# A change to a kernel

A Trainium2 kernel in raw Bass. Each change is traced through the code before it is run; then its result is given, and at the end why.

## The inputs

From the reference program:

~~~python
D_MODEL = 1024
BATCH = 1
SEQ = 512
DEPTH = 1
ATTN_HEADS = 8
HEAD_DIM = 64
ATTN_WIDTH = ATTN_HEADS * HEAD_DIM
CONV_GROUPS = 8
CONV_CH = D_MODEL - ATTN_WIDTH
MIX_WIDTH = ATTN_WIDTH + CONV_CH
IN_COLS = 3 * ATTN_WIDTH + 2 * CONV_CH
CONV_KERNEL = 31
MOBA_BLOCK = 256
MOBA_TOPK = 3
Q_CHUNK = 128
NUM_BUCKETS = 32
MAX_DISTANCE = 128
D_FF = -(-8 * D_MODEL // (3 * 256)) * 256
RMS_EPS = 1e-6
LN_EPS = 1e-5
NEG_INF = -1e30
ATTN_SCALE = HEAD_DIM ** -0.5
DEPTH_2 = 2
ROT_DIM = HEAD_DIM // 4
ROPE_THETA = 500000.0
Q_BLOCK = 128
EPS = 1e-6
FOX_HEADS = D_MODEL // (2 * HEAD_DIM)
FOX_WIDTH = FOX_HEADS * HEAD_DIM
FOX_FGATE_BIAS = 3.0
DIFF_V_DIM = 2 * HEAD_DIM
DIFF_HEADS = D_MODEL // (2 * DIFF_V_DIM)
DIFF_WIDTH = DIFF_HEADS * DIFF_V_DIM
DSA_HEADS = D_MODEL // (2 * HEAD_DIM)
DSA_NOPE = HEAD_DIM - ROT_DIM
DSA_WIDTH = DSA_HEADS * HEAD_DIM
DSA_KV_RANK = 128
IDX_HEADS = 4
IDX_DIM = 64
IDX_TOPK_MAX = 256
SB_HEADS = D_MODEL // (2 * HEAD_DIM)
D_FF_2 = 2816
def setup_inputs(seed=0):
    out = dict(first_inputs(seed))
    for name, value in second_inputs(seed + 1).items():
        if name != "x":
            out[name + "_2"] = value
    return out
def setup_inputs(seed=0):
    import zlib
    import numpy as np
    out = dict(_drawn_inputs(seed))
    spreads = {}
    factors = {'mix_norm_g': 3.44,
     'conv_ln_g': 2.782,
     'ffn_norm_g': 3.068,
     'ffn_norm_2': 2.965,
     'final_norm_2': 8.077,
     'ev_fgate_b_2': 26.624,
     'ev_subln_2': 4.281,
     'od_kv_norm_2': 8.0,
     'ffn_conv_b_2': 2.908}
    for name, (base, spread) in spreads.items():
        noise = np.random.default_rng([zlib.crc32(name.encode()), seed]).standard_normal(out[name].shape)
        drawn = base * np.exp(spread * noise) if base else spread * noise
        out[name] = __import__('jax').numpy.asarray(drawn.astype(out[name].dtype))
    for name, factor in factors.items():
        out[name] = (out[name] * factor).astype(out[name].dtype)
    return out
~~~

## The kernel

This version passes the check below. Parts that the changes do not touch are left out, as marked.

~~~python
from contextlib import ExitStack
import math
import numpy as np
import concourse.bass as bass
from concourse import mybir
F32 = mybir.dt.float32
F32R = mybir.dt.float32r
BF16 = mybir.dt.bfloat16
I32 = mybir.dt.int32
ALU = mybir.AluOpType
ACT = mybir.ActivationFunctionType
AX = mybir.AxisListType
P = 128
S = 512
D = 1024
DC = D // P
HD = 64
HEADS = 8
FF = 2816
FC = FF // P
QT = S // P
TAPS = 31
PADL = TAPS - 1
RANK = 128
IDXH = 4
# ... lines 26 to 57 left out
FILL, LOWS = {}, {}
_f = _l = 0
for _name, _h, _k in FILLS:
    FILL[_name], LOWS[_name] = _f, _l
# ... lines 62 to 67 left out
def bank_free():
    free = {}
    for name, k in PHASES:
        for j in range(4 if name.startswith("down") else k):
# ... lines 72 to 74 left out
            elif name == "in1":
                free[o] = ("glu", j + 1) if j < 4 else ("qkv", j - 3)
            elif name in ("in2", "in3"):
# ... lines 78 to 84 left out
def plan_units():
    units, n, m, k = {1: [], 2: [], 3: []}, 0, 0, 0
    for group, (t, kind, p) in enumerate((t, kind, p) for t, kind in KINDS for p in range(4)):
        m = 0 if p == 0 else m
        for qt in range(QT):
            u = Unit()
            u.t, u.kind, u.p, u.qt, u.w = t, kind, p, qt, P * (qt + 1)
            u.n, u.m, u.group, u.first, u.last = n, m, group, qt == 0, qt == QT - 1
            n, m, k = n + 1, m + 1, k + (kind != "sb")
# ... lines 94 to 96 left out
KINDS = ((1, "moba"), (2, "fox"), (2, "diff"), (3, "sb"), (3, "dsa"))
# ... lines 98 to 101 left out
SEMS = (
    "consts", "x_in", "x_in2", "pos_in", "bias_in", "rows_out", "bias_out", "fg_out", "nc_in",
    "whi", "wlo", "slab",
    "sq", "sums", "root", "rstd", "u",
    "ahi", "alo", "x",
    "acc", "afree", "evg", "ev",
    "lin", "fconv", "fstep", "silu", "h", "hhi", "hlo",
    "pad", "glu_g", "glu", "taps", "ln_sum", "ln_act", "ln_dve", "brow_mm", "brow_ev", "masks",
# ... lines 110 to 117 stand in the diff
def build(nc, weights, vectors, x_in, positions, bias_rows, buckets, uk, uv,
          squares, ramp, out):
    ctx = ExitStack()
    decay_dram = nc.dram_tensor("decay_rows_scratch", (HEADS, S), F32, kind="Internal").ap()
    rows_dram = nc.dram_tensor("bias_rows_scratch", (HEADS, 640), F32, kind="Internal").ap()
    with ctx:
        def sb(name, shape, dt=F32):
            return ctx.enter_context(nc.sbuf_tensor(name, shape, dt))
        sb("to_kilobyte", [P, 224])
        xT = sb("xT", [P, DC, S])
        a_hi = sb("a_hi", [P, DC, S], F32R)
        a_lo = sb("a_lo", [P, DC, S], F32R)
        raw = sb("raw", [P, 2, 2048])
        w_hi = sb("w_hi", [P, 2, 2048], F32R)
        w_lo = sb("w_lo", [P, 2, 2048], F32R)
        tmp = sb("tmp", [P, 6, S])
        cosT = sb("cosT", [P, S])
        sinT = sb("sinT", [P, S])
        vec = sb("vec", [P, NCOL])
        sq_f = sb("sq_f", [P, 3, P])
        causal = sb("causal", [P, 520], BF16)
        ident_b = sb("ident_b", [P, P], BF16)
        small = sb("small", [P, 16])
        stat = sb("stat", [P, 8, 4])
        sb("to_kilobyte2", [P, 208])
        ones, ident, rotm = sq_f[:, 0, :], sq_f[:, 1, :], sq_f[:, 2, :]
# ... lines 144 to 146 left out
        def area(*wanted):
            with ExitStack() as here:
                return [here.enter_context(nc.sbuf_tensor(n, s, d)) for n, s, d in wanted]
        h_hi, h_lo = area(("h_hi", [P, FC, S], F32R), ("h_lo", [P, FC, S], F32R))
        common = [("ring", [P, 8, S], F32), ("pT", [P, 4, S], F32)]
        ring1, pT1, qk1, v1, bias_t, cu, cacc, brow, bb, oh = area(
            *[(n + "1", s, d) for n, s, d in common],
            ("qk1", [P, 8, S], F32), ("v1", [P, QT, 512], F32), ("bias_t", [P, HEADS, S], F32),
            ("cu", [P, 4, PADL + S], F32), ("cacc", [P, 4, S], F32), ("brow", [HEADS, 640], F32),
            ("bb", [33, HEADS], F32), ("oh", [33, 640], F32))
        ring2, pT2, qk2, v2, ncb, cq_t = area(
# ... lines 158 to 168 stand in the diff
        PT = {1: pT1, 2: pT2, 3: pT3}
        QK = {1: qk1, 2: qk2, 3: qk3}
# ... lines 171 to 176 stand in the diff
            return RING[u.t][:, (2 * u.n + lane) % 8, 0:u.w]
        def lane_scores(u, lane):
            return ps[:, 2 * (u.n % 2) + lane, 0:u.w]
        def lanes_of(u):
            return (0,) if u.kind == "diff" else (0, 1)
        sem = {name: ctx.enter_context(nc.semaphore("s_" + name)) for name in SEMS}
# ... lines 183 to 204 left out
        def _(pool):
            def wait(name, value):
                pool.wait_ge(sem[name], value)
            pool.dma_start(ring1[:, 0:2, :].rearrange("p a b -> p (a b)")[:, 0:520], ramp
                           ).then_inc(sem["pos_in"], 16)
            pool.dma_start(tmp[:, 4, :].bitcast(I32), positions.to_broadcast([P, S])).then_inc(sem["pos_in"], 16)
# ... lines 211 to 215 left out
            for h in range(HEADS):
                mirrored = bass.AP(tensor=rows_dram.tensor, offset=h * 640, ap=[[1, P], [1, S]])
                pool.dma_start(bias_t[:, h, :], mirrored).then_inc(sem["bias_out"], 16)
            def add_squares(k):
                for c in range(1, DC):
# ... lines 221 to 223 left out
                    nc.gpsimd.tensor_tensor(tmp[:, 3, :], tmp[:, 0, :] if c == 1 else tmp[:, 3, :],
                                            tmp[:, c % 2, :], ALU.add).then_inc(sem["acc"], 1)
# ... lines 226 to 229 left out
            for h in range(HEADS):
                row = bass.AP(tensor=decay_dram.tensor, offset=h * S, ap=[[0, P], [1, S]])
# ... lines 232 to 234 left out
            for u in runs_of(2)[0]:
# ... lines 236 to 238 left out
                for lane in range(2):
                    h = 2 * u.p + lane
                    nc.gpsimd.tensor_scalar(tmp[:, a + lane, 0:u.w], ncb[:, h, 0:u.w],
                                            cq_t[:, u.qt, h:h + 1], None, ALU.add).then_inc(sem["age"], 1)
# ... lines 243 to 248 left out
            pool.dma_start(wuk[:, :, :], uk).then_inc(sem["l3_in"], 16)
            pool.dma_start(wuv[:, :], uv).then_inc(sem["l3_in"], 16)
            add_squares(6)
        @block.tensor
        def _(pe):
            def wait(name, value):
                pe.wait_ge(sem[name], value)
# ... lines 256 to 259 left out
            def feature_major(slot, bank, hi, lo, k0, nk, start, stop, fill=None, halves=(0, 1), at=0):
                for k in range(nk):
                    if fill is not None:
                        fill(k0 + k)
                    for half in halves:
                        c = (at + k) * 256 + half * P
                        wh, wl = w_hi[:, slot, c:c + P], w_lo[:, slot, c:c + P]
                        dst = ps[:, bank + half, :]
                        pe.matmul(dst, wh, hi[:, k0 + k, :], start=start and k == 0, stop=False)
                        pe.matmul(dst, wh, lo[:, k0 + k, :], start=False, stop=False)
                        last = pe.matmul(dst, wl, hi[:, k0 + k, :], start=False,
                                         stop=stop and k == nk - 1)
                return last
            def token_major(slot, bank):
                for t in range(QT):
                    dst = ps[:, bank + t // 2, (t % 2) * 256:(t % 2) * 256 + 256]
                    for k in range(DC):
# ... lines 277 to 280 left out
                        last = pe.matmul(dst, al, w_hi[:, slot, c:c + 256], start=False, stop=k == DC - 1)
# ... lines 282 to 284 left out
            def project(name, j, fill=None, halves=(0, 1), tokens=False):
                n, o = BASE[name] + j, PAIR[name] + j
                slab_waits(n, o)
                bank = 2 * (o % 2)
                if tokens:
                    last = token_major(n % 2, bank)
                else:
                    last = feature_major(n % 2, bank, a_hi, a_lo, 0, DC, True, True, fill, halves)
                last.then_inc(sem["slab"], 1)
# ... lines 294 to 296 left out
            def last_out(name):
                n, o = BASE[name] + 3, PAIR[name] + 3
                slab_waits(n, o)
                for k in range(DC):
                    last = feature_major(n % 2, 2 * (o % 2), a_hi, a_lo, k, 1, k == 0, k == DC - 1, at=k)
                    last.then_inc(sem["afree" if k < DC - 1 else "slab"], 1)
# ... lines 303 to 306 left out
            def out_half(name, j, k0, fill=lambda k: None):
# ... lines 308 to 310 left out
                for k in range(k0, k0 + 4):
                    fill(k)
                    for half in range(2):
                        c = k * 256 + half * P
                        wh, wl = w_hi[:, n % 2, c:c + P], w_lo[:, n % 2, c:c + P]
                        dst = ps[:, 2 * (o % 2) + half, :]
                        pe.matmul(dst, wh, a_hi[:, k, :], start=k == 0, stop=False)
                        pe.matmul(dst, wh, a_lo[:, k, :], start=False, stop=False)
                        last = pe.matmul(dst, wl, a_hi[:, k, :], start=False, stop=k == DC - 1)
                if k0:
                    last.then_inc(sem["slab"], 1)
            def out_proj(name, fill):
                wait("oev", UNITS[int(fill[-1])][-1].group + 1)
                wait("alo", LOWS[fill] + (4 if fill != "att3" else 0))
                for j in range(3):
                    project(name, j)
                last_out(name)
            def ffn_up(name, norm, k):
                project(name, 0, in_fill(norm))
                late_sum(k)
                project(name, 1)
                free, value = BANK_FREE[PAIR[name]]
                with pe.Fori(0, FC // 2 - 1) as i:
                    for j in range(2):
# ... lines 335 to 338 left out
                        feature_major(n % 2, 2 * (o % 2), a_hi, a_lo, 0, DC, True, True
# ... lines 340 to 360 left out
                    wait("rope_t", r - 1)
                pe.matmul(ps[:, BT + r % 2, :], rotm, QK[t][:, chunk, :], start=True,
                          stop=True).then_inc(sem["rot"], 1)
            def scores(u):
# ... lines 365 to 382 stand in the diff
                    for lane in range(2):
                        pe.matmul(lane_scores(u, lane)[:, u.w - P:u.w], ident_b[:, :], causal[:, 385:513],
                                  start=False, stop=True).then_inc(sem["sc"], 1)
            def turn(u):
                for lane in lanes_of(u):
                    diff = u.kind == "diff"
                    wait("pr", 2 * u.n + (2 if diff else lane + 1))
                    if u.n >= 1:
                        wait("pt", 2 * (u.n - 1) + (2 if diff else lane + 1))
                    e = lane_ring(u, lane)
                    for b in range(u.qt + 1):
                        m = pe.transpose(ps[:, BT + lane, b * P:(b + 1) * P], e[:, b * P:(b + 1) * P], ident)
                    m.then_inc(sem["tr"], 2 if diff else 1)
# ... lines 396 to 431 stand in the diff
                    if i + AHEAD < n:
# ... lines 433 to 440 stand in the diff
                        h = run[i - 3].p
                        wait("df_sq", h + 1)
                        if h:
                            wait("df_ln", h)
# ... lines 445 to 449 left out
            for j in range(10):
                project("in1", j, in_fill("norm0") if j == 0 else None, tokens=j >= 8)
# ... lines 452 to 462 left out
            wait("oev", UNITS[1][-1].group + 1)
# ... lines 464 to 471 left out
            project("out1", 2)
# ... lines 473 to 478 left out
            pe.matmul(ps[:, 6, 0:2], sq_f[0:HD, 0, :], small[0:HD, 0:2], start=True,
                      stop=True).then_inc(sem["lam_mm"], 1)
            project("in2", 0, in_fill("norm3"), halves=(0,))
            for j in range(1, 6):
                project("in2", j)
            wait("fg_dve", 4)
            for t in range(QT):
# ... lines 486 to 488 left out
            for j in range(6, 10):
                project("in2", j, tokens=j >= 9)
# ... lines 491 to 493 left out
            for j in range(10, 13):
                project("in2", j, tokens=True)
# ... lines 496 to 498 left out
            for run in runs_of(2):
                attend(run)
# ... lines 501 to 503 left out
            def latent():
                wait("kv_sq", 1)
                pe.matmul(ps[:, 6, :], ones, tmp[:, 2, :], start=True, stop=True).then_inc(sem["kv_sum"], 1)
            def index_logits():
                for b in range(1, QT):
                    for h in range(IDXH):
                        g = (b - 1) * IDXH + h
                        if g >= 2:
                            wait("lg_relu", g - 1)
                        f = slice(HD * (h % 2), HD * (h % 2) + HD)
                        pe.matmul(ps[:, 6 + g % 2, 0:P * (b + 1)], qk3[f, 2 + h // 2, b * P:(b + 1) * P],
                                  qk3[f, 1, 0:P * (b + 1)], start=True, stop=True).then_inc(sem["lg_mm"], 1)
            project("in3", 0, in_fill("norm5"))
            project("in3", 1)
            wait("qkv", QKV["in3"] + 1)
            for t in range(QT):
                m = pe.transpose(ps[:, 7, t * P:(t + 1) * P], qk3[:, 0, t * P:(t + 1) * P], ident)
            m.then_inc(sem["iw_tr"], 1)
            rotate(3, 8, 0)
            rotate(3, 9, 1)
            project("in3", 2, halves=(0,))
# ... lines 525 to 527 left out
            project("in3", 3)
            latent()
            wait("rope", 12)
            wait("kv_root", 1)
            wait("iw_ev", 1)
            index_logits()
            project("in3", 4)
# ... lines 535 to 560 stand in the diff
            ffn_down("down3", 2, 7)
        @block.scalar
        def _(act):
            A = nc.scalar
            def wait(name, value):
                act.wait_ge(sem[name], value)
            def split(n):
# ... lines 568 to 572 left out
                A.copy(w_hi[:, n % 2, :], raw[:, n % 2, :]).then_inc(sem["whi"], 1)
            def squares_of(k, c):
# ... lines 575 to 580 left out
                elif c >= 2:
# ... lines 582 to 589 left out
            def parts(name, a):
                for c in range(DC):
                    wait("u", DC * a + c + 1)
                    A.copy(a_hi[:, c, :], tmp[:, 2 + c % 2, :]).then_inc(sem["ahi"], 1)
# ... lines 594 to 602 left out
            def high(name, k, c):
# ... lines 604 to 608 left out
                A.activation(a_hi[:, c, :], xT[:, c, :], ACT.Copy, scale=col("gain", DC * k + c)
                             ).then_inc(sem["ahi"], 1)
# ... lines 611 to 622 left out
            def ffn_first():
                with act.Fori(0, FC // 2) as i:
                    act.preload_act_table_set("silu_and_others")
                    for j in range(2):
# ... lines 627 to 629 left out
                        A.copy(w_hi[:, n % 2, :], raw[:, n % 2, :]).then_inc(sem["whi"], 1)
# ... lines 631 to 633 left out
                        A.copy(h_hi[:, i * 2 + j, :], tmp[:, 3 + j, :]).then_inc(sem["hhi"], 1)
            def ffn_conv(name, f):
                cols = COL["ffn2" if f == 1 else "ffn3"]
                with act.Fori(0, FC // 2) as i:
                    act.preload_act_table_set("silu_and_others")
                    for j in range(2):
# ... lines 640 to 642 left out
                        A.copy(w_hi[:, n % 2, :], raw[:, n % 2, :]).then_inc(sem["whi"], 1)
# ... lines 644 to 657 left out
                        A.copy(h_hi[:, i * 2 + j, :], tmp[:, 3 + j, :]).then_inc(sem["hhi"], 1)
# ... lines 659 to 665 left out
            def sticks(u):
                for lane in range(2):
# ... lines 668 to 670 left out
                    A.activation(tmp[:, (2 * u.m + lane) % 6, 0:u.w], lane_scores(u, lane), ACT.Sigmoid, scale=-1.0
# ... lines 672 to 674 left out
                for lane in range(2):
                    A.activation(lane_ring(u, lane), lane_scores(u, lane), ACT.Sigmoid).then_inc(sem["taken"], 1)
            def move(u):
                if u.n >= 2:
                    wait("pv", u.n - 1)
                for lane in lanes_of(u):
                    diff = u.kind == "diff"
                    wait("tr", 2 * u.n + (2 if diff else lane + 1))
                    A.copy(PT[u.t][:, (2 * u.n + lane) % 4, 0:u.w], ps[:, BT + lane, 0:u.w]
                           ).then_inc(sem["pt"], 2 if diff else 1)
            def out_chunk(u):
                return (4 if u.kind in ("diff", "sb") else 0) + u.p
            def attend(run):
                n, kind = len(run), run[0].kind
                ends = {i: u for i, u in enumerate(run) if u.last}
                for i in range(-AHEAD, n + 6):
                    a = i + AHEAD
                    if a < n:
                        if kind == "sb":
                            sticks(run[a])
                        else:
# ... lines 696 to 702 stand in the diff
                    if kind == "diff":
                        if i - 2 in ends:
                            u = ends[i - 2]
                            wait("pv", u.n + 1)
                            if u.p:
                                wait("df_sum", u.p)
                            A.activation(tmp[:, 0, :], ps[:, BO + u.group % 2, :], ACT.Square
                                         ).then_inc(sem["df_sq"], 1)
                        if i - 4 in ends:
                            u = ends[i - 4]
# ... lines 713 to 716 left out
                            if u.p:
                                wait("oev", u.group)
                            A.activation(tmp[:, 2, :], tmp[:, 1, :], ACT.Exp, scale=-0.5
                                         ).then_inc(sem["df_root"], 1)
                        if i - 6 in ends:
# ... lines 722 to 738 stand in the diff
            act.wait_ge(sem["consts"], 32)
            wait("rope_dve", 1)
            root(0)
            split(0)
# ... lines 743 to 750 left out
            for j in range(10):
# ... lines 752 to 760 left out
                if j >= 4:
# ... lines 762 to 766 left out
                    else:
                        A.copy(v1[:, :, 256 * (j - 8):256 * (j - 7)], bank.rearrange(
# ... lines 769 to 779 left out
            for c in range(4):
# ... lines 781 to 784 left out
                A.copy(a_hi[:, 4 + c, :], tmp[:, c, :]).then_inc(sem["ahi"], 1)
# ... lines 786 to 806 left out
            for run in runs_of(2):
                attend(run)
# ... lines 809 to 813 left out
            for j in range(11):
                split(BASE["in3"] + j + 2)
                if j == 2:
                    wait("qkv", QKV["in3"] + 3)
                    A.activation(tmp[:, 2, :], ckv[:, :], ACT.Square).then_inc(sem["kv_sq"], 1)
                if j == 3:
                    wait("kv_sum", 1)
                    A.activation(tmp[:, 4, :], ps[:, 6, :], ACT.Sqrt, bias=col("eps"), scale=1.0 / RANK
                                 ).then_inc(sem["kv_root"], 1)
                    for g in range(12):
                        b = 1 + g // IDXH
                        wait("lg_mm", g + 1)
                        if g >= 2:
# ... lines 827 to 840 stand in the diff
            out_phase("down3", 7)
            root(7)
        @block.vector
        def _(dve):
            Vv = nc.vector
            def wait(name, value):
                dve.wait_ge(sem[name], value)
            def split(n):
# ... lines 849 to 851 left out
                Vv.tensor_tensor(w_lo[:, n % 2, :], raw[:, n % 2, :], w_hi[:, n % 2, :].bitcast(F32),
                                 ALU.subtract).then_inc(sem["wlo"], 1)
            def low(c, src, n):
                wait("ahi", n)
                Vv.tensor_tensor(a_lo[:, c, :], src, a_hi[:, c, :].bitcast(F32), ALU.subtract
                                 ).then_inc(sem["alo"], 1)
            def normed(k, name, a):
                wait("rstd", k + 1)
                for c in range(DC + 1):
# ... lines 861 to 866 left out
                    if c:
                        low(c - 1, tmp[:, 2 + (c - 1) % 2, :], FILL[name] + c)
# ... lines 869 to 874 left out
            def out_phase(name):
                per = 3 if name.startswith("down") else 1
                for p in range(4):
                    for t in range(per):
                        n = BASE[name] + per * p + t
                        if t == per - 1:
                            wait("slab", n + 1)
                            bank = 2 * ((PAIR[name] + p) % 2)
                            for half in range(2):
                                c = 2 * p + half
                                Vv.tensor_tensor(xT[:, c, :], xT[:, c, :], ps[:, bank + half, :], ALU.add
                                                 ).then_inc(sem["x"], 1)
                        split(n + 2)
            def low_x(name, k, c):
                wait("ahi", FILL[name] + c + 1)
                Vv.scalar_tensor_tensor(out=a_lo[:, c, :], in0=xT[:, c, :], scalar=col("gain", DC * k + c),
                                        in1=a_hi[:, c, :].bitcast(F32), op0=ALU.mult, op1=ALU.subtract
                                        ).then_inc(sem["alo"], 1)
            def add_x(name, p):
                wait("slab", BASE[name] + p + 1)
                for half in range(2):
                    c = 2 * p + half
                    Vv.tensor_tensor(xT[:, c, :], xT[:, c, :], ps[:, 2 * ((PAIR[name] + p) % 2) + half, :],
                                     ALU.add).then_inc(sem["x"], 1)
# ... lines 899 to 914 left out
            def ffn_first():
                with dve.Fori(0, FC // 2) as i:
                    for j in range(2):
# ... lines 918 to 921 left out
                        Vv.tensor_tensor(w_lo[:, n % 2, :], raw[:, n % 2, :], w_hi[:, n % 2, :].bitcast(F32),
                                         ALU.subtract).then_inc(sem["wlo"], 1)
# ... lines 924 to 931 left out
            def h_low(i, f, j):
                dve.wait_ge(sem["hhi"], i * 2 + (FC * f + j + 1))
                Vv.tensor_tensor(h_lo[:, i * 2 + j, :], tmp[:, 3 + j, :], h_hi[:, i * 2 + j, :].bitcast(F32),
                                 ALU.subtract).then_inc(sem["hlo"], 1)
            def ffn_conv(name, f):
                cols = COL["ffn2" if f == 1 else "ffn3"]
                with dve.Fori(0, FC // 2) as i:
                    for j in range(2):
# ... lines 940 to 946 left out
                        Vv.tensor_tensor(w_lo[:, n % 2, :], raw[:, n % 2, :], w_hi[:, n % 2, :].bitcast(F32),
                                         ALU.subtract).then_inc(sem["wlo"], 1)
                        for tap in (1, 0):
                            for g in (1, 0):
# ... lines 951 to 957 left out
                                step = Vv.scalar_tensor_tensor(out=to, in0=tmp[:, g, 0:S - lag], scalar=w, in1=to,
                                                               op0=ALU.mult, op1=ALU.add)
# ... lines 960 to 973 left out
            def taps(count):
                for _ in range(count):
# ... lines 976 to 979 left out
                    src = cu[:, c, j:j + S]
                    if j == 0:
                        wait("glu", c + 1)
                        Vv.tensor_scalar(cacc[:, c, :], src, col("conv_w", c * TAPS), col("conv_b", c),
                                         ALU.mult, ALU.add).then_inc(sem["taps"], 1)
                    else:
                        wait("taps", latest[c])
                        Vv.scalar_tensor_tensor(out=cacc[:, c, :], in0=src, scalar=col("conv_w", c * TAPS + j),
                                                in1=cacc[:, c, :], op0=ALU.mult, op1=ALU.add
# ... lines 989 to 991 left out
            def move_features(name, j, dst, scale, halves=2):
# ... lines 993 to 995 left out
                Vv.tensor_scalar(dst, ps[:, bank:bank + halves, :], scale, None, ALU.mult
# ... lines 997 to 1003 left out
            def rope(t, r, chunk):
# ... lines 1005 to 1011 left out
                Vv.tensor_tensor(x, x, sc, ALU.add).then_inc(sem["rope"], 1)
            def taken(u):
                if u.n >= 4:
                    wait("tr", 2 * (u.n - 4) + 2)
                for lane in range(2):
                    h = 2 * u.p + lane
                    slot = (2 * u.n + lane) % 8
                    dst, src = lane_ring(u, lane), lane_scores(u, lane)
                    wait("sc", 2 * u.n + lane + 1)
                    if u.kind == "moba":
                        mask = bias_t[:, h, 0:u.w][:, ::-1]
                    elif u.kind == "fox":
                        wait("dec", u.m + 1)
                        mask = tmp[:, (2 * u.m + lane) % 4, 0:u.w]
# ... lines 1026 to 1031 stand in the diff
            def sb_left(u):
                t = [tmp[:, (2 * u.m + lane) % 6, 0:u.w] for lane in range(2)]
                for lane in range(2):
                    wait("sb_act", 2 * u.m + lane + 1)
                    back = t[lane][:, ::-1]
# ... lines 1037 to 1042 left out
            def factors(u):
# ... lines 1044 to 1047 left out
                if u.kind != "diff":
# ... lines 1049 to 1056 left out
                Vv.scalar_tensor_tensor(out=e, in0=e, scalar=stat[:, a, 2:3], in1=e2, op0=ALU.mult,
                                        op1=ALU.add).then_inc(sem["pr"], 2)
            fills = {"att1": 0, "att2": 0, "att3": 0}
            def attend(run, spare=lambda: None):
                n, kind = len(run), run[0].kind
                ends = {i: u for i, u in enumerate(run) if u.last}
                name = f"att{run[0].t}"
                for i in range(-AHEAD, n + 6):
                    a = i + AHEAD
                    if a < n and kind != "sb":
                        taken(run[a])
                    if 0 <= a - 1 < n:
                        if kind == "sb":
                            sb_left(run[a - 1])
                        else:
# ... lines 1072 to 1078 stand in the diff
                        wait("ahi", FILL[name] + fills[name])
                        Vv.tensor_tensor(a_lo[:, c, :], ps[:, BO + u.group % 2, :],
                                         a_hi[:, c, :].bitcast(F32), ALU.subtract).then_inc(sem["oev"], 1)
                    if kind == "diff" and i - 5 in ends:
                        u = ends[i - 5]
                        wait("df_root", u.p + 1)
                        if u.p:
                            wait("alo", LOWS[name] + u.p)
                        Vv.scalar_tensor_tensor(out=tmp[:, 3, :], in0=ps[:, BO + u.group % 2, :],
                                                scalar=small[:, 6:7], in1=tmp[:, 2, :], op0=ALU.mult,
                                                op1=ALU.mult).then_inc(sem["oev"], 1)
                    if kind == "diff" and i - 6 in ends:
# ... lines 1091 to 1108 stand in the diff
                           ).then_inc(sem["masks"], 1)
            Vv.tensor_copy(ident_b[:, :], ident)
            wait("masks", 1)
            Vv.memset(cu[:, :, 0:PADL], 0.0).then_inc(sem["pad"], 1)
            n_rope = 0
# ... lines 1114 to 1124 left out
            rope_step(Vv.tensor_scalar(turns, ang, 1.0 / (2 * math.pi), MAGIC, ALU.mult, ALU.add))
            wait("rope_dve", 3)
            Vv.tensor_scalar(turns, turns, MAGIC, None, ALU.subtract).then_inc(sem["pad"], 1)
            wait("pad", 2)
            for part, value in enumerate(TWO_PI):
                rope_step(Vv.scalar_tensor_tensor(out=ang, in0=turns, scalar=-value, in1=ang,
                                                  op0=ALU.mult, op1=ALU.add))
# ... lines 1132 to 1135 left out
            for j in range(10):
                o = PAIR["in1"] + j
                if j < 4:
                    wait("glu_g", j + 1)
                    Vv.tensor_tensor(cu[:, j, PADL:PADL + S], ps[:, 2 * (o % 2), :], tmp[:, 0, :], ALU.mult
# ... lines 1141 to 1155 left out
            for c in range(4):
                Vv.scalar_tensor_tensor(out=cacc[:, c, :], in0=ps[:, BT, :], scalar=-1.0 / 512,
                                        in1=cacc[:, c, :], op0=ALU.mult, op1=ALU.add).then_inc(sem["ln_dve"], 1)
# ... lines 1159 to 1162 left out
            for c in range(4):
                low(4 + c, tmp[:, c, :], FILL["att1"] + 5 + c)
# ... lines 1165 to 1169 left out
            lam = vec[0:HD, COL["lam"]:COL["lam"] + 4]
            Vv.tensor_tensor(small[0:HD, 0:2], lam[:, 0:2], lam[:, 2:4], ALU.mult).then_inc(sem["lam_dve"], 1)
            wait("lam_act", 1)
            Vv.tensor_tensor(small[:, 4:5], small[:, 3:4], small[:, 2:3], ALU.subtract).then_inc(sem["lam_dve"], 1)
            wait("lam_dve", 2)
            Vv.tensor_scalar(small[:, 5:6], small[:, 4:5], -LAM_INIT, None, ALU.add)
            Vv.tensor_scalar(small[:, 6:7], col("subln"), 1.0 - LAM_INIT, None, ALU.mult).then_inc(sem["lam_dve"], 1)
            wait("lam_dve", 3)
            for j in range(13):
# ... lines 1179 to 1192 left out
                if j == 1:
                    wait("fg_act", 3)
                    Vv.tensor_tensor(fg[:, 2, :], fg[:, 2, :], fg[:, 1, :], ALU.subtract).then_inc(sem["fg_dve"], 1)
# ... lines 1196 to 1215 left out
            def top_rounds(count):
                for _ in range(count):
# ... lines 1218 to 1220 left out
                    for b in range(3):
                        if r:
                            wait("topr", 3 * (r - 1) + b + 1)
                        Vv.max(max8[:, b, :], score[:, b, 0:P * (b + 2)]).then_inc(sem["top8"], 1)
                    for b in range(3):
                        wait("top8", 3 * r + b + 1)
                        Vv.match_replace(score[:, b, 0:P * (b + 2)], max8[:, b, :], score[:, b, 0:P * (b + 2)],
                                         TAKEN).then_inc(sem["topr"], 1)
                    done_top[0] += 1
            def index_scores():
                wait("iw_tr", 1)
                Vv.tensor_scalar(iwq[:, :, :], ps[:, 7, :].rearrange("p (t f) -> p t f", f=P)[:, :, 32:36],
                                 IDXH ** -0.5, None, ALU.mult).then_inc(sem["iw_ev"], 1)
                for b in range(3):
                    Vv.memset(score[:, b, 0:P * (b + 1)], 0.0)
                    Vv.tensor_copy(score[:, b, P * (b + 1):P * (b + 2)], tri_b).then_inc(sem["score"], 1)
            def add_heads():
                wait("iw_ev", 1)
                for g in range(12):
                    b, h = g // IDXH, g % IDXH
                    wait("lg_relu", g + 1)
                    wait("score", 3 + g)
                    dst = score[:, b, 0:P * (b + 2)]
                    Vv.scalar_tensor_tensor(out=dst, in0=tmp[:, g % 2, 0:P * (b + 2)],
                                            scalar=iwq[:, b + 1, h:h + 1], in1=dst, op0=ALU.mult,
                                            op1=ALU.add).then_inc(sem["score"], 1)
            for j in range(11):
                if j == 0:
                    move_features("in3", 0, qk3[:, 0:2, :], 1.0)
                elif j == 1:
                    move_features("in3", 1, qk3[:, 2:4, :], 1.0)
                elif j == 2:
                    move_features("in3", 2, ckv[:, :].unsqueeze(1), 1.0, halves=1)
                elif j < 9:
                    move_features("in3", j, qk3[:, 2 * (j - 3) + 4:2 * (j - 3) + 6, :],
                                  1.0 if j >= 7 else SCALE)
                else:
                    move_tokens("in3", j, v3, 256 * (j - 9))
                split(BASE["in3"] + j + 2)
                if j == 1:
# ... lines 1261 to 1263 left out
                    Vv.tensor_scalar(qk3[:, 0, :], qk3[:, 0, :], col("rope_rows"), None, ALU.mult
                                     ).then_inc(sem["kv_dve"], 1)
# ... lines 1266 to 1269 left out
                if j == 3:
                    wait("kv_root", 1)
                    Vv.reciprocal(tmp[:, 5, :], tmp[:, 4, :]).then_inc(sem["pad"], 1)
                    wait("pad", 3)
                    Vv.scalar_tensor_tensor(out=ckv[:, :], in0=ckv[:, :], scalar=col("kv_norm"),
                                            in1=tmp[:, 5, :], op0=ALU.mult, op1=ALU.mult
                                            ).then_inc(sem["kv_dve"], 1)
                    add_heads()
                if j == 4:
                    rope(3, 12, 4)
                    rope(3, 13, 5)
                if j == 5:
                    rope(3, 14, 6)
# ... lines 1283 to 1288 stand in the diff
            Vv.tensor_copy(selm[:, 0, 0:P], tri_b).then_inc(sem["selm"], 1)
# ... lines 1290 to 1298 stand in the diff
            out_phase("down3")
            normed_residual(7)
def bucket_rows():
    dist = np.arange(640) - 127
# ... lines 1303 to 1315 left out
def slabs(w, columns):
# ... lines 1317 to 1319 left out
    for cols in columns:
        cols = np.concatenate([cols, np.full(256 - len(cols), -1)]).astype(np.int64)
        out.append(w[:, cols].reshape(K // P, P, 256).transpose(1, 0, 2))
    return out
def pack_weights(w_in, w_out, w_gate, w_up, w_down, ev_in, ev_out, od_in, od_out, ffn_in, ffn_out):
# ... lines 1325 to 1349 left out
    ckv, ckr, ciq, ciw, cik, sq = 512, 640, 656, 912, 916, 980
    res += slabs(od_in, [
        np.concatenate([r(ckr, 16), none(16), r(ciw, 4), none(28), r(ckr, 16), none(48), r(cik, 64), r(cik, 64)]),
        r(ciq, 256), r(ckv, 128), r(0, 256), r(256, 256)] + [r(sq + 256 * j, 256) for j in range(6)])
# ... lines 1354 to 1356 left out
    return np.stack(res).reshape(len(res), P, 2048)
def pack_vectors(gains, conv_w, conv_b, ln_g, ln_b, ffn_w, ffn_b, subln, kv_norm, fgate_b, lams):
# ... lines 1359 to 1361 left out
    put("gain", np.concatenate([g.reshape(DC, P).T for g in gains], axis=1))
    put("conv_w", conv_w.T.reshape(4, P, TAPS).transpose(1, 0, 2).reshape(P, 4 * TAPS))
    for name, a in (("conv_b", conv_b), ("ln_g", ln_g), ("ln_b", ln_b)):
        put(name, a.reshape(4, P).T)
    for layer, name in enumerate(("ffn2", "ffn3")):
        both = np.concatenate([ffn_w[layer], ffn_b[layer][None]], axis=0)
        put(name, both.reshape(4, 2, FC, P).transpose(3, 2, 1, 0).reshape(P, FC * 8))
    put("subln", subln.reshape(P, 1))
    put("kv_norm", kv_norm.reshape(P, 1))
    put("fgate_b", fgate_b.reshape(HEADS, 1))
    put("lam", np.stack(lams, axis=1))
    row = np.arange(P) % HD
# ... lines 1374 to 1379 left out
def kernel(**inputs):
# ... lines 1381 to 1385 left out
    uk = a["od_w_uk_2"][0].transpose(1, 2, 0)
    uk = np.concatenate([np.zeros((HEADS, 16, RANK), np.float32), uk], axis=1)
    arrays = {
# ... lines 1389 to 1395 left out
            a["ffn_conv_w_2"], a["ffn_conv_b_2"], a["ev_subln_2"][0], a["od_kv_norm_2"][0],
            a["ev_fgate_b_2"][0],
            [a["ev_lambda_q1_2"][0], a["ev_lambda_q2_2"][0], a["ev_lambda_k1_2"][0], a["ev_lambda_k2_2"][0]]),
        "x_in": a["x"][0].T.reshape(DC, P, S),
# ... lines 1400 to 1406 stand in the diff
    }
    arrays = {k + "_dram": np.ascontiguousarray(v) for k, v in arrays.items()}
    args = [nc.dram_tensor(k, v.shape, mybir.dt.from_np(v.dtype), kind="ExternalInput").ap()
            for k, v in arrays.items()]
    out = nc.dram_tensor("out_dram", (DC, P, S), F32, kind="ExternalOutput").ap()
    build(nc, *args, out)
    r = run_bass_kernel_spmd(nc, [arrays], core_ids=[0])
    return r.results[0]["out_dram"].reshape(D, S).T.reshape(1, S, D)
~~~

## The check

Each version is built for the chip and then run in the instruction-level simulator with its race detector on. The run must end, and the outputs must be finite and agree with the reference within bounds. A version can fail by a data race, a semaphore race, a deadlock, NaN or inf, wrong values, a read of memory that it has not written, or a refusal by the build. The simulator fills memory that was never written with NaN and refuses most reads of bytes that still belong to an earlier tile.

## Change 1, to the kernel above

~~~diff
--- before.py
+++ after.py
@@ -110,8 +110,8 @@
     "rope_dve", "rope_act",
     "qkv", "rot", "rope_t", "rope_c", "rope", "fg_act", "fg_dve", "cq_mm", "cq_ev", "age", "dec",
     "lam_dve", "lam_mm", "lam_act",
-    "l3_in", "kv_sq", "kv_sum", "kv_root", "kv_dve", "kv_tr", "kv_ev", "iw_tr", "iw_ev",
-    "lg_mm", "lg_relu", "score", "top8", "topr", "selm", "qa_mm", "qa_ev", "qa_ev2", "ol_ev", "ol_ev2", "uv_mm",
+    "l3_in", "kv_sq", "kv_sum", "kv_root", "kv_dve", "v_mm", "v_ev", "k_mm", "k_ev", "iw_tr", "iw_ev",
+    "lg_mm", "lg_relu", "score", "top8", "topr", "selm",
     "sc", "taken", "ex", "rc", "pr", "tr", "pt", "pv", "sb_act", "sb_dve",
     "df_e2", "df_sq", "df_sum", "df_ln", "df_root", "oev",
 )
@@ -158,11 +158,10 @@
             *[(n + "2", s, d) for n, s, d in common],
             ("qk2", [P, 16, S], F32), ("v2", [P, QT, 1024], F32), ("ncb", [P, HEADS, S], F32),
             ("cq_t", [P, QT, HEADS], F32))
-        ring3, pT3, qk3, v3, ckv, ckv_t, olat, wuk, wuv, iwq, score, selm, max8 = area(
+        ring3, pT3, qk3, v3, ckv, v4, wuk, wuv, iwq, score, selm, max8 = area(
             *[(n + "3", s, d) for n, s, d in common],
             ("qk3", [P, 16, S], F32), ("v3", [P, QT, 512], F32), ("ckv", [P, S], F32),
-            ("ckv_t", [P, QT, RANK], F32), ("olat", [P, 2, S], F32),
-            ("wuk", [P, 4, RANK], F32), ("wuv", [P, 512], F32), ("iwq", [P, QT, IDXH], F32),
+            ("v4", [P, QT, 512], F32), ("wuk", [RANK, 4, P], F32), ("wuv", [P, 512], F32), ("iwq", [P, QT, IDXH], F32),
             ("score", [P, 3, S], F32), ("selm", [P, 4, S], BF16), ("max8", [P, 3, 8], F32))
         fg = tmp[0:HEADS, 3:6, :]
         RING = {1: ring1, 2: ring2, 3: ring3}
@@ -171,6 +170,7 @@
         V = {1: v1, 2: v2, 3: v3}
         ps = ctx.enter_context(nc.psum_tensor("ps", [P, 8, 512], F32))
         BX, BT, BO = 3, 4, 6
+        KEYS = (1, 2, 3, 0)
         def lane_rows(lane):
             return slice(HD * lane, HD * lane + HD)
         def lane_ring(u, lane):
@@ -365,18 +365,14 @@
                 q = slice(u.qt * P, (u.qt + 1) * P)
                 if u.n >= 2:
                     wait("taken", 2 * (u.n - 1))
-                if u.kind == "dsa":
-                    for lane in range(2):
-                        pe.matmul(lane_scores(u, lane), qk3[:, 8 + 2 * u.p + lane, q], ckv[:, 0:u.w],
-                                  start=True, stop=False)
                 for lane in range(2):
                     f = lane_rows(lane)
                     if u.kind == "dsa":
-                        qq, kk = qk3[f, 4 + u.p, q], qk3[f, 0, 0:u.w]
+                        qq, kk = qk3[f, 4 + u.p, q], qk3[f, KEYS[u.p], 0:u.w]
                     else:
                         c = 8 if u.kind in ("diff", "sb") else 0
                         qq, kk = QK[u.t][f, c + u.p, q], QK[u.t][f, c + 4 + u.p, 0:u.w]
-                    m = pe.matmul(lane_scores(u, lane), qq, kk, start=u.kind != "dsa", stop=u.kind != "sb")
+                    m = pe.matmul(lane_scores(u, lane), qq, kk, start=True, stop=u.kind != "sb")
                     if u.kind != "sb":
                         m.then_inc(sem["sc"], 1)
                 if u.kind == "sb":
@@ -396,36 +392,35 @@
             def values(u):
                 wait("pt", 2 * u.n + 2)
                 if u.first and u.group >= 2:
-                    wait("oev", u.group if u.kind == "dsa" else u.group - 1)
+                    wait("oev", u.group - 1)
                 q = slice(u.qt * P, (u.qt + 1) * P)
                 for b in range(u.qt + 1):
                     for lane in lanes_of(u):
                         h = 2 * u.p + lane
                         p = PT[u.t][:, (2 * u.n + lane) % 4, b * P:(b + 1) * P]
-                        if u.kind == "dsa":
-                            vv, dst = ckv_t[:, b, :], ps[:, BO + lane, q]
-                        elif u.kind == "diff":
+                        if u.kind == "diff":
                             vv, dst = v2[:, b, 512 + u.p * P:512 + (u.p + 1) * P], ps[:, BO + u.group % 2, q]
                         else:
-                            vv = V[u.t][:, b, h * HD:(h + 1) * HD]
+                            vv = (v4 if u.kind == "dsa" else V[u.t])[:, b, h * HD:(h + 1) * HD]
                             dst = ps[lane_rows(lane), BO + u.group % 2, q]
                         m = pe.matmul(dst, vv, p, start=b == 0, stop=b == u.qt)
                 m.then_inc(sem["pv"], 1)
-            def absorb(p):
-                for lane in range(2):
-                    if p >= 2:
-                        wait("qa_ev2" if lane else "qa_ev", p - 1)
-                    f = lane_rows(lane)
-                    pe.matmul(ps[:, 2 * (p % 2) + lane, :], wuk[f, p, :], qk3[f, 4 + p, :], start=True,
-                              stop=True).then_inc(sem["qa_mm"], 1)
-            def from_latent(u):
-                wait("ol_ev", u.p + 1)
-                wait("ol_ev2", u.p + 1)
-                for lane in range(2):
-                    h = 2 * u.p + lane
-                    m = pe.matmul(ps[lane_rows(lane), BO, :], wuv[:, h * HD:(h + 1) * HD], olat[:, lane, :],
-                                  start=True, stop=True)
-                m.then_inc(sem["uv_mm"], 1)
+            def expand_values(t):
+                if t == 0:
+                    pe.wait_ge(sem["l3_in"], 32)
+                    wait("kv_dve", 2)
+                    wait("lg_relu", 12)
+                if t >= 2:
+                    wait("v_ev", t - 1)
+                pe.matmul(ps[:, 6 + t % 2, :], ckv[:, t * P:(t + 1) * P], wuv[:, :], start=True, stop=True
+                          ).then_inc(sem["v_mm"], 1)
+            def expand_keys(p):
+                if p < 2:
+                    wait("v_ev", p + 3)
+                else:
+                    wait("k_ev", p - 1)
+                pe.matmul(ps[:, 6 + p % 2, :], wuk[:, p, :], ckv[:, :], start=True, stop=True
+                          ).then_inc(sem["k_mm"], 1)
             def attend(run):
                 n, kind = len(run), run[0].kind
                 for i in range(-AHEAD, n + 4):
@@ -433,8 +428,6 @@
                         scores(run[i + AHEAD])
                     if 0 <= i < n:
                         turn(run[i])
-                    if kind == "dsa" and 0 <= i - 2 < n and run[i - 2].last:
-                        from_latent(run[i - 2])
                     if 1 <= i <= n:
                         values(run[i - 1])
                     if kind == "diff" and 0 <= i - 3 < n and run[i - 3].last:
@@ -535,26 +528,27 @@
             wait("qkv", QKV["in3"] + 4)
             rotate(3, 12, 4)
             rotate(3, 13, 5)
-            wait("kv_dve", 2)
-            wait("lg_relu", 12)
-            for t in range(QT):
-                m = pe.transpose(ps[:, 6, t * P:(t + 1) * P], ckv[:, t * P:(t + 1) * P], ident)
-            m.then_inc(sem["kv_tr"], 1)
             project("in3", 5)
             wait("qkv", QKV["in3"] + 5)
             rotate(3, 14, 6)
             rotate(3, 15, 7)
-            for j in range(6, 11):
-                project("in3", j, tokens=j >= 9)
+            expand_values(0)
+            expand_values(1)
+            project("in3", 6)
+            expand_values(2)
+            expand_values(3)
+            project("in3", 7)
+            expand_keys(0)
+            expand_keys(1)
+            project("in3", 8)
+            expand_keys(2)
+            expand_keys(3)
+            project("in3", 9, tokens=True)
+            project("in3", 10, tokens=True)
             wait("qkv", QKV["in3"] + 11)
             wait("rope", 16)
-            wait("kv_ev", 1)
+            wait("k_ev", 4)
             attend(runs_of(3)[0])
-            pe.wait_ge(sem["l3_in"], 32)
-            for p in range(4):
-                absorb(p)
-            wait("qa_ev", 4)
-            wait("qa_ev2", 4)
             attend(runs_of(3)[1])
             out_proj("out3", "att3")
             ffn_up("up3", "norm6", 6)
@@ -696,7 +690,7 @@
                             exps(run[a])
                     if 0 <= i < n:
                         move(run[i])
-                    if kind in ("moba", "fox", "sb") and i - 2 in ends:
+                    if kind != "diff" and i - 2 in ends:
                         u = ends[i - 2]
                         wait("pv", u.n + 1)
                         A.copy(a_hi[:, out_chunk(u), :], ps[:, BO + u.group % 2, :]).then_inc(sem["ahi"], 1)
@@ -722,17 +716,6 @@
                             u = ends[i - 6]
                             wait("oev", u.group + 1)
                             A.copy(a_hi[:, out_chunk(u), :], tmp[:, 3, :]).then_inc(sem["ahi"], 1)
-                    if kind == "dsa":
-                        if i - 1 in ends:
-                            u = ends[i - 1]
-                            wait("pv", u.n + 1)
-                            if u.p:
-                                wait("uv_mm", u.p)
-                            A.copy(olat[:, 0, :], ps[:, BO, :]).then_inc(sem["ol_ev"], 1)
-                        if i - 2 in ends:
-                            u = ends[i - 2]
-                            wait("uv_mm", u.p + 1)
-                            A.copy(a_hi[:, out_chunk(u), :], ps[:, BO, :]).then_inc(sem["ahi"], 1)
             act.preload_act_table_set("natural_log_exp_and_others")
             for c in range(DC):
                 squares_of(0, c)
@@ -827,14 +810,12 @@
                             wait("score", 3 + g - 1)
                         A.activation(tmp[:, g % 2, 0:P * (b + 1)], ps[:, 6 + g % 2, 0:P * (b + 1)], ACT.Relu
                                      ).then_inc(sem["lg_relu"], 1)
-                if j == 4:
-                    wait("kv_tr", 1)
-                    A.copy(ckv_t[:, :, :], ps[:, 6, :].rearrange("p (t r) -> p t r", t=QT)).then_inc(sem["kv_ev"], 1)
+                if j in (5, 6):
+                    for t in (2 * j - 10, 2 * j - 9):
+                        wait("v_mm", t + 1)
+                        A.copy(v4[:, t, :], ps[:, 6 + t % 2, :]).then_inc(sem["v_ev"], 1)
             attend(runs_of(3)[0])
             act.preload_act_table_set("natural_log_exp_and_others")
-            for p in range(4):
-                wait("qa_mm", 2 * p + 1)
-                A.copy(qk3[:, 8 + 2 * p, :], ps[:, 2 * (p % 2), :]).then_inc(sem["qa_ev"], 1)
             attend(runs_of(3)[1])
             late_phase("out3", 6)
             ffn_conv("up3", 2)
@@ -1026,6 +1007,7 @@
                     elif u.kind == "diff":
                         mask = causal[:, S - u.w:S]
                     else:
+                        wait("selm", u.qt + 1)
                         mask = selm[:, u.qt, 0:u.w]
                     Vv.tensor_tensor_reduce(out=dst, in0=src, in1=mask, scale=-1.0, scalar=3e38, op0=ALU.add,
                                             op1=ALU.min, accum_out=stat[:, slot, 0:1]).then_inc(sem["taken"], 1)
@@ -1072,7 +1054,7 @@
                             factors(run[a - 1])
                     if 0 <= i < n:
                         spare()
-                    if kind in ("moba", "fox", "sb") and i - 2 in ends:
+                    if kind != "diff" and i - 2 in ends:
                         u = ends[i - 2]
                         fills[name] += 1
                         c = (4 if kind == "sb" else 0) + u.p
@@ -1091,18 +1073,6 @@
                         u = ends[i - 6]
                         fills[name] += 1
                         low(4 + u.p, tmp[:, 3, :], FILL[name] + fills[name])
-                    if kind == "dsa" and i - 1 in ends:
-                        u = ends[i - 1]
-                        wait("pv", u.n + 1)
-                        if u.p:
-                            wait("uv_mm", u.p)
-                        Vv.tensor_copy(olat[:, 1, :], ps[:, BO + 1, :]).then_inc(sem["ol_ev2"], 1)
-                    if kind == "dsa" and i - 2 in ends:
-                        u = ends[i - 2]
-                        fills[name] += 1
-                        wait("ahi", FILL[name] + fills[name])
-                        Vv.tensor_tensor(a_lo[:, u.p, :], ps[:, BO, :], a_hi[:, u.p, :].bitcast(F32),
-                                         ALU.subtract).then_inc(sem["oev"], 1)
             dve.wait_ge(sem["consts"], 32)
             dve.wait_ge(sem["pos_in"], 32)
             Vv.tensor_copy(causal[:, :], ring1[:, 0:2, :].rearrange("p a b -> p (a b)")[:, 0:520]
@@ -1283,6 +1253,11 @@
                     rope(3, 15, 7)
                 if j >= 4:
                     top_rounds(2)
+                if j in (7, 8):
+                    for p in (2 * j - 14, 2 * j - 13):
+                        wait("k_mm", p + 1)
+                        Vv.tensor_tensor(qk3[:, KEYS[p], :], ps[:, 6 + p % 2, :], qk3[:, 0, :], ALU.add
+                                         ).then_inc(sem["k_ev"], 1)
             attend(runs_of(3)[0], lambda: top_rounds(1))
             top_rounds(TOPK // 8)
             wait("topr", 3 * TOPK // 8)
@@ -1290,9 +1265,6 @@
             for b in range(3):
                 Vv.tensor_scalar(selm[:, b + 1, 0:P * (b + 2)], score[:, b, 0:P * (b + 2)], TAKEN / 2, NEG,
                                  ALU.is_gt, ALU.mult).then_inc(sem["selm"], 1)
-            for p in range(4):
-                wait("qa_mm", 2 * p + 2)
-                Vv.tensor_copy(qk3[:, 9 + 2 * p, :], ps[:, 2 * (p % 2) + 1, :]).then_inc(sem["qa_ev2"], 1)
             attend(runs_of(3)[1])
             late_phase("out3", "norm6", 6)
             ffn_conv("up3", 2)
@@ -1400,7 +1372,7 @@
         "positions": a["positions_2"],
         "bias_rows": bias_rows,
         "buckets": bucket_rows(),
-        "uk": uk.reshape(4, P, RANK).transpose(1, 0, 2),
+        "uk": uk.reshape(4, P, RANK).transpose(2, 0, 1),
         "uv": a["od_w_uv_2"][0].reshape(RANK, 512),
         "squares": square_tables(),
         "ramp": np.where(np.arange(520)[None, :] - 384 > np.arange(P)[:, None], NEG, 0).astype(np.float32),
~~~

### Trace

1. Hunks in order.
 - SEMS: eight names go (`kv_tr`, `kv_ev`, `qa_mm`, `qa_ev`, `qa_ev2`, `ol_ev`, `ol_ev2`, `uv_mm`); `v_mm`, `v_ev`, `k_mm`, `k_ev` come.
 - Area 3: `ckv_t` and `olat` go, `v4` [P,4,512] comes, `wuk` becomes [RANK,4,P].
 - `KEYS = (1, 2, 3, 0)`: chunks of `qk3`.
 - `scores`: the dsa first matmul goes; keys come from `qk3[f, KEYS[p]]`.
 - `values`: dsa uses `v4`, bank `BO + group % 2`, wait `oev` >= group-1.
 - `absorb` and `from_latent` become `expand_values` and `expand_keys`, banks 6 and 7.
 - PE in3: expansions are interleaved with projects 6 to 9.
 - ACT: `v_ev` copies at j = 5, 6; dsa output joins the common branch.
 - DVE: `wait("selm", u.qt + 1)`, common output branch, `k_ev` adds at j = 7, 8; `qa_ev2` copies go.
 - Host: `uk` transposed (2,0,1).

2. Space. Area 3 in bytes: ring 16384, pT 8192, qk3 32768, v3 8192, ckv 2048, v4 8192, wuk 2048, wuv 2048, iwq 64, score 6144, selm 4096, max8 96: 90272. Area 2: 16384 + 8192 + 32768 + 16384 + 16384 + 128 = 90240. Area 3 is now the largest, by 32 bytes. The fixed tiles without `vec` sum to 119440. NCOL is not printed; the printed `put` calls account for about 560 columns, about 2.3 KB. The total is near 212000 against the about 208 KiB that the Trainium skill's SBUF page gives as usable. Roughly 0.9 KB remains, so an overflow is unlikely, though the exact total cannot be formed.

3. Shapes. `uk` is [8, 64, 128] with 16 zero rows per head; `reshape(4, P, RANK).transpose(2, 0, 1)` gives [rank, pair, feature], which matches `wuk`. `expand_keys` contracts rank: `wuk[:, p, :]` as stationary, `ckv` [128, 512] moving, output [128 features, 512], one bank. `expand_values` takes `ckv[:, t*P:(t+1)*P]` and `wuv` [128, 512]; the output is [tokens, 512]. All are fp32 SBUF operands into PSUM. The layout agrees with `v4[:, b, h*HD:(h+1)*HD]`.

4. Does the sum make the right key? Chunk 0 has the rope key in rows 0–15 and 64–79, and the `iw` columns in rows 32–35. DVE multiplies it by `col("rope_rows")` at j = 1; the old score matmul used this chunk over all 64 rows, and q there had nonzero nope rows, so those rows had to be zero already. Rows 0–15 of each head in the expansion are zero by the host padding. Thus PSUM + chunk 0 is the complete key, and q·k equals the old absorbed sum.

5. Do the key writes overtake readers? Chunks 1, 2, 3 are read by `index_logits`. Its twelve results pass through `lg_relu`; DVE waits for all twelve in `add_heads` at j = 3, long before j = 7. Chunk 0 was read by the `iw` transposes and `rotate(3, 8, 0)`, before its rope.

6. Is the DVE read of chunk 0 at j = 7 ordered after the rope write, since the same engine gives no such order by itself? PE does `wait("rope", 12)` before `index_logits`, then `lg_mm`, `lg_relu`, and DVE's `wait("lg_relu", g + 1)`: a full semaphore path. For p = 3 the add writes chunk 0 in place, after p = 0, 1, 2 have read it. That is write-after-read in DVE order; an op does not start before its predecessor's pipe is empty by the VectorE page, so the earlier reads are over. KEYS places 0 last, as this needs.

7. Banks 6 and 7 by hand. t=0 in bank 6 after `lg_relu` 12; t=1 in bank 7 under the same wait. The DVE read of bank 7 for `iwq` closed at PE's `wait("iw_ev", 1)`. t=2 waits `v_ev` 1, t=3 waits `v_ev` 2. Key 0 in bank 6 waits `v_ev` 3, key 1 in bank 7 waits `v_ev` 4. Key 2 waits `k_ev` 1, key 3 waits `k_ev` 2. Attention waits `k_ev` 4 before using these banks as BO. Each overwrite follows exactly the evacuation of that bank. Projections stay in banks 0–3 and rotations in 4–5.

8. Inputs: `l3_in` 32 covers both DMAs; `kv_dve` 2 is the normalized `ckv`. The Pool waits before those DMAs are left out; `wuk` and `wuv` moved by 2 KiB within the region shared with `h_lo`, as they did lie in it before. No printed line shows a conflict.

9. Can the interleaving lock? ACT j=5 splits slab +7 (needs slab +5 consumed), then waits `v_mm` 1, 2; PE issues those right after project 5 and rotations, before project 6. PE's project 6 needs slab +6, split at j=4. At ACT j=6, split +8 needs project 6 done; PE then runs expansions 2, 3, which wait `v_ev` 1, 2 from j=5. Key 0 and 1 wait `v_ev` 3, 4 from j=6, after project 7, whose slab was split at j=5. DVE j=7 moves project 7, splits +9, and waits `k_mm` 1, 2; PE has keys 0, 1 directly after project 7. Project 8 needs split +8 (DVE j=6) and the bank of project 6. Keys 2, 3 need `k_ev` 1, 2 from j=7. DVE j=8 splits +10 before `k_mm` 3, 4. Nothing waits backwards.

10. `values` for dsa: sb groups are 12–15, dsa 16–19. Group 16 uses bank 6, last held by group 14, and waits `oev` 15, which includes group 14. Group 17 waits 16, group 19 waits 18. The two lanes write partitions 0–63 and 64–127, different quadrants, so their start flags do not disturb each other. `v4` is complete through PE's earlier `v_ev` 4.

11. Removed block between the two attends: do `taken` counts from ACT (sb) and DVE (dsa) get mixed? PE's `turn` of the last sb unit waits for its `pr`, whose probabilities are built from the sigmoid results that carry `taken`; every sb increment precedes any dsa score. DVE's ring writes still wait `tr` 2*(n-4)+2.

12. `selm` is incremented by the copy and three times by the loop: 4 in all. `wait("selm", u.qt + 1)` asks 1 to 4, and the writes precede `attend(runs_of(3)[1])` on DVE, so it is met; it replaces the distance that the four `qa_ev2` copies gave.

13. Output: ACT copies after `pv` u.n+1 into `a_hi[:, p]`, DVE waits `ahi` and increments `oev` once per group. The last count is 20, which is what `out_proj` waits for. `fills` still advances eight times, and no printed line uses a removed name.

14. Weighing: no fault was established. The riskiest new access is the in-place write of `qk3` chunk 0 for p = 3 along with its earlier reads; the `rope` 12 to `lg_relu` path orders it after the rope write. The small residual risks are the unprinted space total and the unprinted Pool wait. The forecast is a pass.

Verdict before the run: it passes the check (chance of passing: 86 in 100).

### Result

The version passed the check. It also gave the right result on a Trainium2 chip.

## Why change 1 passed

A near version failed with a data race:

~~~text
RaceCondition: Single-core race (core 0)
READ(selm) without proper synchronization with prior op WRITE(selm) which is DVE instruction #1257, but this READ is only synchronized with DVE instructions through #1254.
Prior Instruction I-10684 : DVE TensorCopy wait:S[s_topr]>=48 out=[dt.bfloat16@selm_set:[[2048, 128], [1, 128]]] in=[dt.bfloat16@causal_set+384:[[520, 128], [1, 128]]]  update:S[s_selm]++1
[cut]
~~~

From that version to this one:

~~~diff
--- before.py
+++ after.py
@@ -1008,4 +1008,5 @@
                         mask = causal[:, S - u.w:S]
                     else:
+                        wait("selm", u.qt + 1)
                         mask = selm[:, u.qt, 0:u.w]
                     Vv.tensor_tensor_reduce(out=dst, in0=src, in1=mask, scale=-1.0, scalar=3e38, op0=ALU.add,
~~~

The easiest place to break was DVE's read of `selm` in dsa `taken`, just after the same engine writes it. The VectorE page of the Trainium skill states that the DRAIN after every DVE op does not make a same-engine read-after-write safe; the checker wants a wait or an explicit drain.

The old kernel had one by a detour. DVE's `qa_ev2` copies came after the `selm` writes, PE did `wait("qa_ev2", 4)` before `attend(runs_of(3)[1])`, and DVE then waited on `sc`. This change deletes those copies and waits. On PE, `scores` of the first two dsa units wait only on `taken` counts of sb units, which ACT increments and which carry nothing about `selm`, so their `sc` no longer covers the writes.

The near version lacks only `wait("selm", u.qt + 1)`. Its message names the copy into `selm` that waits `topr` 48 and increments `selm`, write #1257, with the read synchronized only through #1254. The reader is cut from the message; it is likely the first dsa `tensor_tensor_reduce`, with `mask = selm[:, u.qt, 0:u.w]`.

In the passing version the copy gives count 1 and the loop gives 2 to 4, in slot order, so `u.qt + 1` covers exactly the slot read. The version also gave the right result on a chip.

The trace in hindsight. The forecast was right. Step 12 decided it: it counts four `selm` increments and shows that the wait is met before each read.

Step 12 is false in "replaces the distance that the four `qa_ev2` copies gave": they gave a semaphore chain, `qa_ev2` to PE to `sc`.

Step 6 is false in "an op does not start before its predecessor's pipe is empty": the VectorE page says an op that is not held starts earlier. `k_mm` 4 implies only `k_ev` 2, so no semaphore orders the p = 2 read of chunk 0 before the p = 3 write.

Steps 2 and 8 rested on an unprinted total and unprinted Pool waits, step 11 partly on left-out lines; the pass settles space and those waits for the checker.

To carry over. When a change deletes copies or waits between a VectorE write and a later VectorE read of the same buffer, check whether they carried the only semaphore path between the two, and that an explicit wait on the writer's count replaces it.
